# A change to a kernel

A Trainium2 kernel in raw Bass. Each change is traced through the code before it is run; then its result is given, and at the end why.

## The inputs

From the reference program:

~~~python
D_MODEL = 1024
BATCH = 1
SEQ = 2048
DEPTH = 1
DEC_BATCH = 8
DEC_SEQ = 16
PAST_LEN = 4096
CHUNK = 64
POOL_WINDOWS = (2, 4, 8, 16)
POOL_PAST = max(POOL_WINDOWS) - 1
POOL_WIDTH = D_MODEL // 4
POOL_GROUP = POOL_WIDTH // len(POOL_WINDOWS)
CONV_WIDTH = 3 * D_MODEL // 8
CONV_K = 31
SCONV_WIDTH = D_MODEL - POOL_WIDTH - CONV_WIDTH
SCONV_K = 3
MIX_WIDTH = POOL_WIDTH + CONV_WIDTH + SCONV_WIDTH
IN_WIDTH = POOL_WIDTH + 2 * CONV_WIDTH + 3 * SCONV_WIDTH
D_FF = -(-8 * D_MODEL // (3 * 256)) * 256
EPS = 1e-6
kernel_name = 'hybrid_pool_conv_streaming_step'
_drawn_inputs = setup_inputs
def setup_inputs(seed: int = 0) -> dict:
    key = jax.random.key(seed)
    ks = jax.random.split(key, 25)
    f32 = jnp.float32
    def nrm(k, shape, s):
        return jax.random.normal(k, shape, f32) * s
    D = D_MODEL
    return {
        'x_prompt': nrm(ks[0], (BATCH, SEQ, D), 1.0),
        'x_sample': nrm(ks[1], (DEC_BATCH, DEC_SEQ, D), 1.0),
        'c_prompt': nrm(ks[2], (BATCH, D), 1.0),
        'c_sample': nrm(ks[3], (DEC_BATCH, D), 1.0),
        'state_pool': nrm(ks[4], (DEPTH, DEC_BATCH, POOL_PAST, POOL_WIDTH), 1.0),
        'state_conv': nrm(ks[5], (DEPTH, DEC_BATCH, CONV_K - 1, CONV_WIDTH), 0.5),
        'state_sconv': nrm(ks[6], (DEPTH, DEC_BATCH, SCONV_K - 1, SCONV_WIDTH), 1.0),
        'w_ada': nrm(ks[7], (DEPTH, D, 6 * D), 0.5 * D ** -0.5),
        'b_ada': nrm(ks[8], (DEPTH, 6 * D), 0.02),
        'g_pre_mix': 1.0 + nrm(ks[9], (DEPTH, D), 0.05),
        'g_post_mix': 1.0 + nrm(ks[10], (DEPTH, D), 0.05),
        'g_pre_ffn': 1.0 + nrm(ks[11], (DEPTH, D), 0.05),
        'g_post_ffn': 1.0 + nrm(ks[12], (DEPTH, D), 0.05),
        'w_in': nrm(ks[13], (DEPTH, D, IN_WIDTH), D ** -0.5),
        'w_pool': nrm(ks[14], (DEPTH, len(POOL_WINDOWS), POOL_GROUP, POOL_GROUP), POOL_GROUP ** -0.5),
        's_pool': 1.0 + nrm(ks[15], (DEPTH, POOL_WIDTH), 0.05),
        'w_dw': nrm(ks[16], (DEPTH, CONV_K, CONV_WIDTH), CONV_K ** -0.5),
        'b_dw': nrm(ks[17], (DEPTH, CONV_WIDTH), 0.02),
        'ln_g': 1.0 + nrm(ks[18], (DEPTH, CONV_WIDTH), 0.05),
        'ln_b': nrm(ks[19], (DEPTH, CONV_WIDTH), 0.02),
        'w_sc': nrm(ks[20], (DEPTH, SCONV_K, SCONV_WIDTH), SCONV_K ** -0.5),
        'w_out': nrm(ks[21], (DEPTH, MIX_WIDTH, D), MIX_WIDTH ** -0.5),
        'w_gate': nrm(ks[22], (DEPTH, D, D_FF), D ** -0.5),
        'w_up': nrm(ks[23], (DEPTH, D, D_FF), D ** -0.5),
        'w_down': nrm(ks[24], (DEPTH, D_FF, D), D_FF ** -0.5),
    }
def setup_inputs(seed=0):
    import zlib
    import numpy as np
    out = dict(_drawn_inputs(seed))
    spreads = {}
    factors = {'g_post_mix': 3.474,
     'g_pre_ffn': 2.9,
     'g_post_ffn': 4.042,
     's_pool': 7.748,
     'b_dw': 8.0,
     'ln_g': 7.315,
     'ln_b': 37.401}
    for name, (base, spread) in spreads.items():
        noise = np.random.default_rng([zlib.crc32(name.encode()), seed]).standard_normal(out[name].shape)
        drawn = base * np.exp(spread * noise) if base else spread * noise
        out[name] = __import__('jax').numpy.asarray(drawn.astype(out[name].dtype))
    for name, factor in factors.items():
        out[name] = (out[name] * factor).astype(out[name].dtype)
    return out
~~~

## The kernel

This version passes the check below. Parts that the changes do not touch are left out, as marked.

~~~python
from contextlib import ExitStack
import concourse.bass as bass
from concourse import mybir
F32 = mybir.dt.float32
F32R = mybir.dt.float32r
BF16 = mybir.dt.bfloat16
ALU = mybir.AluOpType
ACT = mybir.ActivationFunctionType
P = 128
D = 1024
KD = D // P
T_SAMPLE, T_PROMPT = 128, 2048
SEQS, STEPS = 8, 16
TILES = (T_SAMPLE + T_PROMPT) // P
TB = 3
NT = [2, 3, 3, 3, 3, 3]
NB = len(NT)
T0 = [sum(NT[:b]) for b in range(NB)]
# ... lines 19 to 23 left out
ROWS = 1 + SEQS
C_PAD, STRIPS = 32, 4
BIAS = C_PAD * (STRIPS - 1) + ROWS
MOD_K = BIAS + 1
WINDOWS = (2, 4, 8, 16)
PAST = max(WINDOWS) - 1
NPOOL, NCONV, NSC = 2, 3, 3
TAPS, STAPS = 31, 3
HIST, SHIST = TAPS - 1, STAPS - 1
NMIX = NPOOL + NCONV + NSC
FF = 2816
WSUM = 512
NF = FF // P
ORDER = [("a", 0), ("g", 0), ("a", 1), ("g", 1), ("a", 2), ("g", 2), ("h", 0), ("c", 0), ("b", 0),
         ("h", 1), ("c", 1), ("b", 1), ("h", 2), ("c", 2), ("b", 2), ("x", 0), ("x", 1)]
NIN = len(ORDER)
# ... lines 40 to 46 left out
RING = 6
G_RING = 3
# ... lines 49 to 58 left out
STREAM = [("in", 0, j_) for j_ in range(NIN)]
# ... lines 60 to 74 left out
UNIT = {key: n for n, key in enumerate(STREAM)}
NORMS = [("M", 0), ("M", 1), ("F", 0)]
RES = [("mix", 0)]
for c_ in range(1, NB):
    if c_ + 1 < NB:
        NORMS.append(("M", c_ + 1))
    NORMS.append(("F", c_))
    RES += [("mix", c_), ("ffn", c_ - 1)]
# ... lines 83 to 94 stand in the diff
E_ONES, E_SELP, E_SELS, E_CNT = 0, P, 2 * P, 3 * P
E_FOLD = E_CNT + NPOOL * PAST
E_END = E_FOLD + ROWS
# ... lines 98 to 101 left out
        self.sem, self.n = sem, 0
# ... lines 103 to 106 left out
def norm(kind, b):
    return NORMS.index((kind, b))
def tiles_before_norm(q):
    return sum(NT[b] for _, b in NORMS[:q])
def loads_before_norm(q):
    return sum(NT[b] for kind, b in NORMS[:q] if kind == "M")
def tiles_before_res(r):
    return sum(NT[b] for _, b in RES[:r])
def tile_order(r):
# ... lines 116 to 122 stand in the diff
    return tiles_before_res(r + 1)
def evac_count(b, j):
    return NIN * b + j + 1
# ... lines 126 to 129 left out
def build(nc, x_all, c_all, consts, consts_a, cols, gpost, b_ada, w_ada, w_mix, w_pool, w_gu, w_dn,
# ... lines 131 to 133 left out
    with ctx:
        def sb(name, shape, dt=F32, scope=ctx, align=ALIGN):
            return scope.enter_context(nc.sbuf_tensor(name, shape, dt, align_bytes=align))
        def sem(name):
            return ctx.enter_context(nc.semaphore(name))
# ... lines 139 to 156 left out
        gate1 = sb("gate1", [P, D])
        gate2 = sb("gate2", [P, D])
        gate2_first = sb("gate2_first", [P, D])
        h_f = sb("h_f", [P, 2, N])
        xt = sb("xt", [P, TB, D])
        xr = sb("xr", [P, TB, D])
# ... lines 163 to 166 left out
        rstd_m = sb("rstd_m", [P, TB])
# ... lines 168 to 172 left out
        with ExitStack() as under:
# ... lines 174 to 181 left out
            gate1_first = sb("gate1_first", [P, D], scope=under)
# ... lines 183 to 188 left out
        ps = ctx.enter_context(nc.psum_tensor("ps", [P, 8, 512], F32))
# ... lines 190 to 204 left out
        res_landed = sem("res_landed")
        stored = sem("stored")
# ... lines 207 to 215 left out
        gates_made = sem("gates_made")
        w_hi = sem("w_hi")
        w_lo = sem("w_lo")
        w_used = sem("w_used")
# ... lines 220 to 222 left out
        t_full = sem("t_full")
# ... lines 224 to 227 left out
        evac_done = sem("evac_done")
# ... lines 229 to 241 left out
        y_lo_ready = sem("y_lo_ready")
        mix_ssq = sem("mix_ssq")
        mix_rstd = sem("mix_rstd")
# ... lines 245 to 250 stand in the diff
        g_lo_ready = sem("g_lo_ready")
        act_step = sem("act_step")
        vec_step = sem("vec_step")
# ... lines 254 to 256 left out
        y_v = y_all.rearrange("(n p) d -> p n d", p=P)
# ... lines 258 to 267 left out
        def y_low(i):
            kind, j = Y[i]
            return y_pr[:, SLOT[kind] + j, :]
        def y_high(i):
            if Y[i][0] == "g":
                return y_ws[:, Y[i][1], 0:N]
            kind, j = HIGH[Y[i]]
            return y_pr[:, SLOT[kind] + j, :]
        def sum_bank(r, t):
            return 0 if r == RES.index(("mix", NB - 1)) and t == 0 else 2 + 2 * t
# ... lines 278 to 283 stand in the diff
        def h_float(q, k):
            if NORMS[q][1] == 0:
                return (h_wait if q else h_first)[:, k, :]
# ... lines 287 to 291 left out
        def _(sp):
# ... lines 293 to 301 left out
            def load(*key):
                n = UNIT[key]
                if n >= RING:
                    sp.wait_ge(w_used, n - RING + 1)
# ... lines 306 to 308 left out
            def load_x(b):
                for t in range(NT[b]):
                    sp.dma_start(xt[:, t, :], x_v[:, T0[b] + t, :]).then_inc(x_landed, 16)
            def load_res(src, b):
                for t in range(NT[b]):
                    sp.dma_start(xr[:, t, :], src[:, T0[b] + t, :]).then_inc(res_landed, 16)
            def store(dst, kind, b):
                sp.wait_ge(res_tiles, res_all(RES.index((kind, b))))
                sp.dma_start(dst[:, T0[b]:T0[b] + NT[b], :], xr[:, 0:NT[b], :]).then_inc(stored, 16)
            def wait_stored(kind, b):
                sp.wait_ge(stored, 16 * (RES.index((kind, b)) + 1))
# ... lines 320 to 334 left out
            for j in range(NIN):
# ... lines 336 to 343 left out
                if j == 8:
                    sp.wait_ge(t_full, KD)
# ... lines 346 to 377 left out
            for c in range(NB):
                for k in range(NMIX):
                    load("out", c, k)
                    if c == 0 and k == 1:
                        sp.wait_ge(four_used, len(FOURS))
                        for i, dst in enumerate((gate1, gate2)):
                            sp.dma_start(dst[:, :], gpost[i:i + 1, :].to_broadcast([P, D])).then_inc(gpost_landed, 16)
                        load_res(x_v, 0)
                if c + 1 < NB:
                    for j in range(0 if c else EARLY, NIN):
# ... lines 388 to 392 left out
                        if j == 15 and c:
                            wait_stored("mix", c)
                            sp.wait_ge(xn_ready, norm("F", c) + 1)
                            load_res(x1_v, c - 1)
                if c:
                    for k in range(NF):
# ... lines 399 to 401 left out
                        if c == NB - 1 and k == 14:
                            wait_stored("mix", c)
                            sp.wait_ge(xn_ready, norm("F", c) + 1)
                            load_res(x1_v, c - 1)
                for m in range(NF):
                    for i in range(2):
                        load("gu", c, m, i)
                    if m == 4 and c + 2 < NB:
                        sp.wait_ge(t_full, KD * (norm("F", c) + 1))
                        if c:
                            sp.wait_ge(res_tiles, res_all(RES.index(("ffn", c - 1))))
# ... lines 413 to 415 left out
                    if m == 9:
                        if c:
                            wait_stored("ffn", c - 1)
                        else:
                            wait_stored("mix", 0)
                            sp.wait_ge(xn_ready, norm("F", 0) + 1)
                        load_res(*((x_v, c + 1) if c + 1 < NB else (x1_v, c)))
                    if m == 15 and c == NB - 2:
                        store_states(True)
# ... lines 425 to 441 stand in the diff
                    strip = C_PAD * (k % STRIPS)
                    out = ps[strip:strip + C_PAD, 2 + g, :].rearrange("p (a n) -> p a n", a=STRIPS)
                    last = nc.tensor.matmul(out, c_s[:, k, :], pre[:, STRIPS * g:STRIPS * g + STRIPS, k * P:(k + 1) * P],
                                            start=k < STRIPS, stop=k >= STRIPS, tile_position=(0, strip),
                                            skip_group_check=True)
                last.then_inc(pre_used, 1)
            def ada_units(f):
# ... lines 449 to 453 left out
                for h in range(2):
                    for i in range(STRIPS):
                        strip = C_PAD * i
                        last = nc.tensor.matmul(ps[strip:strip + C_PAD, 2 + 2 * ADA_PAIR[g] + h, :], c_s[:, k0 + i, :],
                                                four_place(f, i)[:, 512 * h:512 * h + 512], start=k0 == 0,
                                                stop=k0 + STRIPS == KD, tile_position=(0, strip), skip_group_check=True)
                last.then_inc(four_used, 1)
            def ada_columns(bank, ks):
                for i in range(2):
                    for n, k in enumerate(ks):
                        o = (i * len(ks) + n) * ROWS
                        last = mm(ps[:, bank, o:o + ROWS], mod[:, i, k * P:(k + 1) * P],
                                  con_a[0:MOD_K, E_FOLD:E_FOLD + ROWS], True, True)
                last.then_inc(cols_full, 1)
# ... lines 468 to 472 left out
            def gate_rows(i):
                e, row = E_SELP if i % 2 else E_SELS, PART_ROW[5 if i >= 2 else 2]
                pe.wait_ge(ada_read, PART_READ[5 if i >= 2 else 2])
                if i:
                    pe.wait_ge(gates_made, i)
                else:
                    pe.wait_ge(mod_ready, 2 * GROUPS + 2)
                for h in range(2):
                    last = mm(ps[:, 6 + h, :], con_a[0:MOD_K, e:e + P], mod[:, row, 512 * h:512 * h + 512], True, True)
                last.then_inc(gates_full, 1)
            def transposes(q, k):
# ... lines 484 to 496 stand in the diff
                    if wait_h:
                        pe.wait_ge(h_lo_ready, KD * q + k + 1)
# ... lines 499 to 504 stand in the diff
                pe.wait_ge(evac_done, evac_count(0, j - 2))
                pe.wait_ge(w_landed[n % RING], landed(n))
                for k in range(KD):
                    last = mm(ps[:, j % 2, 0:NT[0] * P], chan(raw[:, n % RING, :])[:, k, :], h_first[:, k, :],
                              k == 0, k == KD - 1)
# ... lines 510 to 516 stand in the diff
                elif b == 1:
                    pe.wait_ge(t_read, KD * (q + 1))
# ... lines 519 to 525 stand in the diff
                        s, c, bank = n % RING, slice(t * P, (t + 1) * P), sum_bank(r, t)
                        if first and before is not None:
                            before(t)
                        if t == tiles[0]:
                            pe.wait_ge(parts, count)
                            wait_split(n)
                        for st, mv, one, two in ((high, whi, first, False), (high, wlo, False, False),
                                                 (low, whi, False, end)):
                            for h in range(2):
                                w = slice(512 * h, 512 * h + 512)
# ... lines 536 to 548 stand in the diff
                        pe.wait_ge(silu_ready, ff_count(c - 1, NF - 1))
                        pe.wait_ge(g_ready, ff_count(c - 1, NF - 1))
# ... lines 551 to 557 stand in the diff
                for k in ks:
                    at = NF * b + k
                    units.append((UNIT["dn", b, k], g_hi[:, at % G_RING, :], g_lo[:, at % G_RING, :], k == 0, k == NF - 1,
# ... lines 561 to 567 stand in the diff
                by_rows(r, tile_order(r) if b == NB - 1 else range(NT[b]), units, before)
            def gate_up(b, m):
                q, w = norm("F", b), NT[b] * P
                for i in range(2):
                    n = UNIT["gu", b, m, i]
# ... lines 573 to 583 stand in the diff
                w = NT[b] * P
                out = ps[:, 2 + i, 0:w]
                if i < NPOOL:
# ... lines 587 to 590 left out
                    last = mm(out, w_pl[:, i, :], pslot("g", i)[:, 0:w], True, True)
                elif b and i == 2:
                    pe.wait_ge(z_summed, b)
                    last = mm(out, ones, pslot("g", 2)[:, 0:w], True, True)
                elif b:
                    pe.wait_ge(zsq_summed, b)
                    last = mm(out, ones, pslot("b", 0)[:, 0:w], True, True)
                elif i == 2:
                    pe.wait_ge(z_ready, NCONV * (b + 1))
                    for j in range(NCONV):
                        last = mm(out, ones, pslot("a", j)[:, 0:w], j == 0, j == NCONV - 1)
                else:
                    pe.wait_ge(zsq_ready, NCONV * (b + 1))
                    for j in range(NCONV):
                        last = mm(out, ones, pslot("b", j)[:, 0:w], j == 0, j == NCONV - 1)
                last.then_inc(stage_full, 1)
# ... lines 607 to 624 left out
            pe.wait_ge(evac_done, evac_count(0, NIN - 1))
# ... lines 626 to 644 left out
            for c in range(NB):
# ... lines 646 to 653 left out
                if c + 1 < NB:
                    for j in range(0 if c else EARLY, NIN):
# ... lines 656 to 659 left out
                        elif c == 0 and j == EARLY + 5:
                            gate_rows(3)
                        if c == 0:
                            for ch in F_AFTER.get(j, ()):
# ... lines 664 to 673 stand in the diff
                                pe.wait_ge(evac_done, evac_count(c + 1, NIN - 1))
# ... lines 675 to 684 stand in the diff
                down(NB - 1, [k])
            down(NB - 1, range(NF - G_RING, NF))
        @block.scalar
        def _(act):
# ... lines 689 to 692 left out
                nc.scalar.activation(whi[:, s, :], raw[:, s, :], ACT.Copy).then_inc(w_hi, 1)
            def ahead(*key):
# ... lines 695 to 701 stand in the diff
                        act.wait_ge(x_landed, 16 * (loads_before_norm(q) + NT[b]))
                    src = xt[:, t, :]
# ... lines 704 to 710 stand in the diff
                    .then_inc(x_ssq, 1)
            def x_normalise(q, t):
                kind, b = NORMS[q]
                if t == 0:
                    act.wait_ge(x_rstd, q + 1)
                    if kind == "F":
                        act.wait_ge(t_full, KD * q)
                src = xt if kind == "M" else xr
                i = nc.scalar.activation(xt[:, t, :], src[:, t, :], ACT.Copy, scale=rstd_x[:, t:t + 1])
                if t == NT[b] - 1:
# ... lines 721 to 729 stand in the diff
                        act.wait_ge(mix_ssq, tiles_before_res(r) + i)
                    nc.scalar.activation(junk[:, :], bank_pair(sum_bank(r, t)), ACT.Square, scale=D ** -0.5,
                                         accum_out=ssq_m[:, t:t + 1]).then_inc(mix_ssq, 1)
            def modulate(q, k):
                kind, b = NORMS[q]
                ph, w, c0 = int(kind == "F"), NT[b] * P, P if b == 0 else 0
# ... lines 736 to 739 left out
                act.wait_ge(t_full, KD * q + k + 1)
                if KD * q + k >= 2 and q != norm("F", 0):
# ... lines 742 to 744 left out
                nc.scalar.activation(h_float(q, k)[:, c0:w], ps[:, t_bank(q, k), c0:w], ACT.Identity,
                                     scale=shsc[:, 2 * ph + 1, k, 0:1], bias=shsc[:, 2 * ph, k, 0:1])\
                    .then_inc(t_read, 1)
# ... lines 748 to 753 stand in the diff
                w = NT[b] * P
                act.wait_ge(w_used, UNIT["in", b, j] + 1)
                src = ps[:, in_bank(b, j), 0:w]
# ... lines 757 to 759 left out
                elif b == 0:
# ... lines 761 to 766 left out
                i.then_inc(evac_done, 1)
# ... lines 768 to 777 left out
            def centred_squares(b):
                w = NT[b] * P
                for j in range(NCONV):
                    act.wait_ge(zc_ready, NCONV * b + j + 1)
                    nc.scalar.activation(pslot("b", j)[:, 0:w], pslot("a", j)[:, 0:w], ACT.Square).then_inc(zsq_ready, 1)
# ... lines 783 to 792 left out
            def y_split(b, i):
# ... lines 794 to 802 left out
                nc.scalar.activation(y_high(i)[:, 0:w], pslot(kind, c)[:, 0:w], ACT.Copy).then_inc(y_hi_ready, 1)
# ... lines 804 to 812 left out
            def hidden_high(b, k):
                at = NF * b + k
                act.wait_ge(g_ready, at + 1)
                if at >= G_RING:
                    b0, k0 = divmod(at - G_RING, NF)
                    act.wait_ge(w_used, UNIT["dn", b0, k0] + 1)
                w = NT[b] * P
                nc.scalar.activation(g_hi[:, at % G_RING, 0:w], g_f[:, k, 0:w], ACT.Copy).then_inc(g_hi_ready, 1)
# ... lines 821 to 827 left out
            def ada_out(g):
                act.wait_ge(four_used, FOURS.index(2 * g + 1) + 1)
# ... lines 830 to 865 left out
            for j in range(3):
                ahead("in", 1, j)
# ... lines 868 to 871 left out
            for c in range(NPOOL):
                pooled_out(0, c)
# ... lines 874 to 882 stand in the diff
            conformer_out(0)
            ahead("in", 1, 5)
            evacuate(1, 5)
            for c in range(NB):
                for k in range(NMIX):
                    ahead("out", c, k)
                    if 0 < c < NB - 1:
                        for ch in CHUNKS_AFTER.get(k, []):
                            modulate(norm("M", c + 1), ch)
                            h_split(norm("M", c + 1), ch)
                    elif c and k >= NMIX - G_RING:
                        hidden_high(c - 1, k - (NMIX - G_RING))
                if c + 1 < NB:
                    j0 = 0 if c else EARLY
                    for j in range(j0, NIN):
# ... lines 898 to 903 stand in the diff
                                modulate(norm("F", 0), ch)
                        if j == j0 + 3:
                            for t in range(NT[c]):
                                x_square(norm("F", c), t)
                        if j == j0 + 5:
                            for t in range(NT[c]):
# ... lines 910 to 929 stand in the diff
                        if k >= 6 and k % 2 == 0 and ch < KD:
                            modulate(norm("F", c), ch)
                            h_split(norm("F", c), ch)
                for m in range(NF):
                    if c and m == 0:
                        mix_squares("ffn", c - 1)
                    for i in range(2):
                        ahead("gu", c, m, i)
                    act.wait_ge(w_used, UNIT["gu", c, m, 0] + 1)
# ... lines 939 to 946 left out
                    if c + 2 < NB and m == 11:
                        for t in range(NT[c + 2]):
                            x_normalise(norm("M", c + 2), t)
                    if c + 1 < NB:
                        s = STATS_AT[c]
                        if m == s:
                            for i in range(NPOOL):
                                pooled_out(c + 1, i)
                            mean_out(c + 1)
                            for i in range(NY1):
# ... lines 957 to 965 stand in the diff
            for k in range(NF):
                if k + 4 < NF:
                    ahead("dn", NB - 1, k)
                if k + 2 < NF:
                    hidden_high(NB - 1, k + 2)
            mix_squares("ffn", NB - 1)
        @block.gpsimd
        def _(pool):
# ... lines 974 to 983 left out
            def x_rstds(kind, b):
                q = norm(kind, b)
                pool.wait_ge(x_ssq, tiles_before_norm(q + 1))
                rstd(ssq_x, rstd_x, 0, NT[b], x_rstd)
# ... lines 988 to 993 stand in the diff
                    for i, t in enumerate(order[1:]):
                        pool.wait_ge(mix_ssq, tiles_before_res(r) + i + 2)
                        rstd(ssq_m, rstd_m, t, t + 1, mix_rstd)
                else:
                    pool.wait_ge(mix_ssq, res_all(r))
                    lo, hi = min(order[1:]), max(order[1:])
                    if hi - lo == len(order) - 2:
# ... lines 1001 to 1018 left out
        def _(dve):
# ... lines 1020 to 1023 left out
            tt = nc.vector.tensor_tensor
            stt = nc.vector.scalar_tensor_tensor
            def seqs(ap):
                return ap.rearrange("p (s t) -> p s t", s=SEQS)
            def low(n):
                s = n % RING
                dve.wait_ge(w_hi, splits(n))
                tt(wlo[:, s, :], raw[:, s, :], whi[:, s, :].bitcast(F32), ALU.subtract).then_inc(w_lo, 1)
            def ahead(*key):
                n = UNIT[key] + LEAD
                if n < TOTAL and not whole(n):
                    low(n)
            def columns(i, bank, ks):
# ... lines 1037 to 1041 left out
                stt(shsc[:, 2 * i + 1, at, :], src[:, 1, :, :], 1.0,
                    col[:, g0:g0 + n].unsqueeze(2).to_broadcast([P, n, ROWS]), ALU.add, ALU.mult).then_inc(mod_ready, 1)
            def gate(i, bank):
                dve.wait_ge(gates_full, i + 1)
                src = ps[:, bank:bank + 2, :].rearrange("p a n -> p (a n)")
                dst, by = ((gate1_first, gate1), (gate1, gate1), (gate2_first, gate2), (gate2, gate2))[i]
                tt(dst[:, :], src, by[:, :], ALU.mult).then_inc(gates_made, 1)
            def modulate_samples(q, k):
# ... lines 1050 to 1052 left out
                dve.wait_ge(t_full, KD * q + k + 1)
# ... lines 1054 to 1060 left out
            def h_rest(q, k):
                w = NT[NORMS[q][1]] * P
                dve.wait_ge(h_hi_ready, KD * q + k + 1)
                tt(h_lo[:, k, 0:w], h_float(q, k)[:, 0:w], h_hi[:, k, 0:w].bitcast(F32), ALU.subtract)\
                    .then_inc(h_lo_ready, 1)
            def hidden_low(b, k):
                at, w = NF * b + k, NT[b] * P
# ... lines 1068 to 1095 stand in the diff
                w = NT[b] * P
                np_ = w - c0
                pc = slice(c0, w)
                def raw_in(kind, j):
                    if b == 1 and (kind, j) in ORDER[:EARLY]:
                        return early[:, ORDER.index((kind, j)), :]
# ... lines 1102 to 1112 left out
                def glu(j):
                    dve.wait_ge(evac_done, evac_count(b, ORDER.index(("g", j))))
# ... lines 1115 to 1125 left out
                def tap(j, k, at):
# ... lines 1127 to 1129 left out
                    elif k == TAPS - 1:
                        z = tokens("a", j)
                        if b == 1:
                            dve.wait_ge(w_used, UNIT["out", 0, NMIX - 1] + 1)
# ... lines 1134 to 1144 left out
                def short_conv(j):
                    dve.wait_ge(evac_done, evac_count(b, ORDER.index(("b", j))))
# ... lines 1147 to 1163 left out
                    tt(h, c, g, ALU.mult).then_inc(yc_ready, 1)
# ... lines 1165 to 1184 left out
                def pooling(c):
                    dve.wait_ge(evac_done, evac_count(b, ORDER.index(("x", c))))
# ... lines 1187 to 1266 left out
            def add_three(b, kind, into, done):
# ... lines 1268 to 1270 left out
                tt(into, into, x2, ALU.add).then_inc(done, 1)
            def sum_z(b):
                dve.wait_ge(z_ready, NCONV * (b + 1))
                dve.wait_ge(evac_done, evac_count(b, NIN - 1))
# ... lines 1275 to 1278 left out
            def centre(b):
                w = NT[b] * P
                dve.wait_ge(stage_read, stage(b, 2))
                for j in range(NCONV):
                    z = pslot("a", j)[:, 0:w]
                    tt(z, z, pslot("g", 2)[:, 0:w], ALU.subtract).then_inc(zc_ready, 1)
            def y_rest(b, i0, i1):
                w = NT[b] * P
                for i in range(i0, i1):
                    dve.wait_ge(y_hi_ready, NMIX * b + i + 1)
                    tt(y_low(i)[:, 0:w], pslot(*Y[i])[:, 0:w], y_high(i)[:, 0:w].bitcast(F32), ALU.subtract)\
                        .then_inc(y_lo_ready, 1)
            def normalise(b):
# ... lines 1292 to 1298 left out
                for j in range(NCONV):
                    z = pslot("a", j)[:, 0:w]
                    tt(z, z, r, ALU.mult).then_inc(zn_ready, 1)
# ... lines 1302 to 1318 left out
            for j in range(NIN):
                if j >= RING - LEAD:
                    ahead("in", 0, j)
                    advance(mixer, IN_FIRST)
            for k in range(KD):
                h_rest(1, k)
# ... lines 1325 to 1334 stand in the diff
            mixer = mixing(1)
            advance(mixer, 5)
            normalise(0)
            ahead("in", 1, 4)
# ... lines 1339 to 1344 left out
            for c in range(NB):
# ... lines 1346 to 1356 left out
                if c + 1 < NB:
                    j0 = 0 if c else EARLY
                    for j in range(j0, NIN):
# ... lines 1360 to 1367 left out
                        first, count = IN_PROJ[c + 1]
                        if j >= first and j != j0 + 1:
                            advance(mixer, count)
                        if c and j >= NIN - 2:
                            hidden_low(c - 1, j - (NIN - 2))
                if c == 0:
                    for ch in range(KD):
# ... lines 1375 to 1385 stand in the diff
                        if c + 1 < NB:
                            advance(mixer, IN_DOWN)
                for m in range(NF):
                    if c and m == 0:
                        residual("ffn", c - 1)
                    for i in range(2):
                        ahead("gu", c, m, i)
                    if c + 1 < NB:
# ... lines 1394 to 1396 left out
                        elif m == s - 1:
                            finish(mixer)
                            sum_z(c + 1)
                        elif m == s + 1:
                            centre(c + 1)
# ... lines 1402 to 1410 stand in the diff
                        dve.wait_ge(states_stored, 48)
                    dve.wait_ge(silu_ready, ff_count(c, m))
                    dve.wait_ge(w_used, UNIT["gu", c, m, 1] + 1)
                    tt(g_f[:, m, 0:w], ps[:, gu_bank(m, 1), 0:w], s_buf[:, m % 2, 0:w], ALU.mult).then_inc(g_ready, 1)
                    if c + 1 == NB and m >= NF - 2:
                        hidden_low(c, m - (NF - 2))
            for k in range(NF):
                if k + 4 < NF:
# ... lines 1419 to 1425 stand in the diff
           w_gate, w_up, w_down):
    import numpy as np
# ... lines 1428 to 1431 left out
    def channel_cols(a):
        n, ch = a.shape
# ... lines 1434 to 1469 left out
    def state_cols(a):
        bb, rows, ch = a.shape
# ... lines 1472 to 1494 left out
~~~

## The check

Each version is built for the chip and then run in the instruction-level simulator with its race detector on. The run must end, and the outputs must be finite and agree with the reference within bounds. A version can fail by a data race, a semaphore race, a deadlock, NaN or inf, wrong values, a read of memory that it has not written, or a refusal by the build. The simulator fills memory that was never written with NaN and refuses most reads of bytes that still belong to an earlier tile.

## Change 1, to the kernel above

~~~diff
--- before.py
+++ after.py
@@ -83,12 +83,13 @@
 RES.append(("ffn", NB - 1))
 CHUNKS_AFTER = {0: [0, 1], 1: [2], 2: [3], 3: [4], 4: [5], 5: [6], 6: [7]}
 STATS_AT = [14, 8, 8, 8, 8]
+VAR_BEHIND = [4, 3, 3, 3, 3]
 IN_FIRST, IN_BETWEEN, IN_EARLY, IN_OUT = 7, 1, 10, 2
 IN_PROJ = [None, (6, 4), (5, 3), (5, 3), (5, 3), (5, 3)]
 IN_DOWN = 3
 IN_GATE_UP = [5, 5, 5, 5, 5]
 HEAD = 8
-F_AFTER = {13: (0, 1), 14: (2, 3), 15: (4, 5), 16: (6, 7)}
+F_AFTER = {12: (0, 1), 13: (2, 3), 14: (4, 5), 15: (6, 7)}
 ADA_PAIR = (0, 1, 0, 0, 1, 1)
 C_ID, C_EPS, C_NHALF = 0, P, P + TB
 C_END = C_NHALF + TB
@@ -116,7 +117,10 @@
     kind, b = RES[r]
     if NT[b] == 2:
         return [0, 1]
-    return [2, 0, 1] if kind == "ffn" else [1, 2, 0] if b == NB - 1 else [0, 1, 2]
+    return [2, 0, 1] if kind == "ffn" else [1, 0, 2] if b == NB - 1 else [0, 1, 2]
+BY_TILE = [RES.index(("mix", NB - 1)), len(RES) - 1]
+def tile_ends(r, i):
+    return (NT[NB - 1] - 1) * BY_TILE.index(r) + i + 1
 def res_tile(r, t):
     return tiles_before_res(r) + tile_order(r).index(t) + 1
 def res_all(r):
@@ -245,6 +249,8 @@
         mix_read = sem("mix_read")
         tile_done = sem("tile_done")
         res_tiles = sem("res_tiles")
+        last_half = sem("last_half")
+        h_free = sem("h_free")
         silu_ready = sem("silu_ready")
         g_ready = sem("g_ready")
         g_hi_ready = sem("g_hi_ready")
@@ -278,6 +284,8 @@
         def bank_pair(bank):
             return ps[:, bank:bank + 2, :].rearrange("p a n -> p (a n)")
         def in_bank(b, j):
+            if b == 1 and j == NIN - 1:
+                return 4
             return j % 2 + (2 if b == 0 and j < 2 else 0)
         def t_bank(q, k):
             return k % 2 + (2 if q == norm("F", 0) else 0)
@@ -425,17 +433,25 @@
             for k in range(NF):
                 load("dn", NB - 1, k)
             r = RES.index(("ffn", NB - 1))
-            for t in tile_order(r):
+            for t in tile_order(r)[:-1]:
                 sp.wait_ge(res_tiles, res_tile(r, t))
                 sp.dma_start(y_v[:, T0[NB - 1] + t, :], xr[:, t, :]).then_inc(stored, 16)
+            t = tile_order(r)[-1]
+            sp.wait_ge(last_half, 1)
+            sp.dma_start(y_v[:, T0[NB - 1] + t, 0:512], xr[:, t, 0:512]).then_inc(stored, 16)
+            sp.wait_ge(res_tiles, res_tile(r, t))
+            sp.dma_start(y_v[:, T0[NB - 1] + t, 512:D], xr[:, t, 512:D]).then_inc(stored, 16)
             sp.wait_ge(states_stored, 16 * 6)
-            sp.wait_ge(stored, 16 * (len(RES) - 1 + NT[NB - 1]))
+            sp.wait_ge(stored, 16 * (len(RES) + NT[NB - 1]))
         @block.tensor
         def _(pe):
             def mm(out, lhsT, rhs, start, stop):
                 return nc.tensor.matmul(out, lhsT, rhs, start=start, stop=stop, skip_group_check=True)
             def wait_split(n):
                 pe.wait_ge(w_lo, splits(n))
+            def wait_sums_read(count):
+                pe.wait_ge(mix_ssq, count)
+                pe.wait_ge(mix_read, count)
             def ada_group(g):
                 pe.wait_ge(pre_landed[g], 16 * STRIPS)
                 for k in range(KD):
@@ -484,13 +500,13 @@
                 if k == 0:
                     pe.wait_ge(xn_ready, q + 1)
                 if q == norm("F", 0) and k < 2:
-                    pe.wait_ge(mix_read, res_all(0))
+                    wait_sums_read(res_all(0))
                 if k >= 2:
                     pe.wait_ge(t_read, KD * q + k - 1)
                 for t in range(NT[NORMS[q][1]]):
                     last = nc.tensor.transpose(ps[:, t_bank(q, k), t * P:(t + 1) * P], xt[:, t, k * P:(k + 1) * P], ident)
                 last.then_inc(t_full, 1)
-            def by_columns(n, out, q, w, wait_h):
+            def by_columns(n, out, q, w, wait_h, free=False):
                 s = n % RING
                 w_h, w_l = chan(whi[:, s, :]), chan(wlo[:, s, :])
                 for k in range(KD):
@@ -499,6 +515,8 @@
                     mm(out, w_h[:, k, :], h_hi[:, k, 0:w], k == 0, False)
                     mm(out, w_h[:, k, :], h_lo[:, k, 0:w], False, False)
                     last = mm(out, w_l[:, k, :], h_hi[:, k, 0:w], False, k == KD - 1)
+                    if free and k < KD - 1:
+                        last.then_inc(h_free, 1)
                 last.then_inc(w_used, 1)
             def project_whole(j):
                 n = UNIT["in", 0, j]
@@ -510,7 +528,9 @@
                 last.then_inc(w_used, 1)
             def project(b, j):
                 n, q, w = UNIT["in", b, j], norm("M", b), NT[b] * P
-                if j >= 2:
+                if in_bank(b, j) == 4:
+                    wait_sums_read(res_all(0))
+                elif j >= 2:
                     pe.wait_ge(evac_done, evac_count(b, j - 2))
                 elif b == 0:
                     pe.wait_ge(ada_read, j + 1)
@@ -519,7 +539,7 @@
                 else:
                     pe.wait_ge(t_read, KD * q + KD - 1 + j)
                 wait_split(n)
-                by_columns(n, ps[:, in_bank(b, j), 0:w], q, w, j == 0)
+                by_columns(n, ps[:, in_bank(b, j), 0:w], q, w, j == 0, b == 1 and j == NIN - 1)
             def by_rows(r, tiles, units, before=None):
                 for t in tiles:
                     for n, high, low, first, end, parts, count in units:
@@ -536,13 +556,13 @@
                                 last = mm(ps[:, bank + h, :], st[:, c], mv[:, s, w], one, two)
                         if t == tiles[-1]:
                             last.then_inc(w_used, 1)
-                        elif end and r == len(RES) - 1:
+                        elif end and r in BY_TILE:
                             last.then_inc(tile_done, 1)
             def mix_out(c, k):
                 n, r = UNIT["out", c, k], RES.index(("mix", c))
                 def before(t):
                     if r and t < NT[RES[r - 1][1]]:
-                        pe.wait_ge(mix_read, res_tile(r - 1, t))
+                        wait_sums_read(res_tile(r - 1, t))
                     if c == 0:
                         pe.wait_ge(*((stage_read, stage(0, 1 + 2 * t)) if t < 2 else (gates_made, 2)))
                     if c and t == TB - 1:
@@ -551,7 +571,7 @@
                     elif c == NB - 1 and t == 0:
                         pe.wait_ge(silu_ready, ff_count(c - 1, NF - 2))
                         pe.wait_ge(g_ready, ff_count(c - 1, NF - 2))
-                by_rows(r, range(NT[c]), [(n, y_high(k), y_low(k), k == 0, k == NMIX - 1, y_lo_ready, NMIX * c + k + 1)],
+                by_rows(r, tile_order(r), [(n, y_high(k), y_low(k), k == 0, k == NMIX - 1, y_lo_ready, NMIX * c + k + 1)],
                         before)
             def down(b, ks):
                 r, units = RES.index(("ffn", b)), []
@@ -561,7 +581,7 @@
                                   g_lo_ready, at + 1))
                 def before(t):
                     if t < NT[RES[r - 1][1]] and sum_bank(r - 1, t) == sum_bank(r, t):
-                        pe.wait_ge(mix_read, res_tile(r - 1, t))
+                        wait_sums_read(res_tile(r - 1, t))
                     if t == TB - 1:
                         pe.wait_ge(silu_ready, ff_count(b, NF - 1))
                         pe.wait_ge(g_ready, ff_count(b, NF - 1))
@@ -573,11 +593,11 @@
                     if m >= 2:
                         pe.wait_ge(g_ready if i else silu_ready, ff_count(b, m - 2))
                     elif m == 0 and b == 0:
-                        pe.wait_ge(evac_done, evac_count(1, NIN - 1))
+                        pe.wait_ge(evac_done, evac_count(1, NIN - 2))
                     elif m == 0:
                         pe.wait_ge(t_read, KD * q + KD - 1 + i)
                     elif i == 0:
-                        pe.wait_ge(mix_read, res_tile(RES.index(("ffn", b - 1)), NT[b - 1] - 1) if b else res_all(0))
+                        wait_sums_read(res_tile(RES.index(("ffn", b - 1)), NT[b - 1] - 1) if b else res_all(0))
                     wait_split(n)
                     by_columns(n, ps[:, gu_bank(m, i), 0:w], q, w, m == 0 and i == 0)
             def statistics(b, i):
@@ -664,10 +684,7 @@
                                 transposes(norm("F", 0), ch)
                 if c:
                     for k in range(NF):
-                        if c < NB - 1 or k >= G_RING:
-                            down(c - 1, [k])
-                        elif k == 0:
-                            down(c - 1, range(G_RING))
+                        down(c - 1, [k])
                         ch = (k - 6) // 2
                         if k >= 6 and k % 2 == 0 and ch < KD:
                             if ch == 0 and c + 1 < NB:
@@ -675,10 +692,10 @@
                             transposes(norm("F", c), ch)
                 for m in range(NF):
                     if c + 1 < NB and m == STATS_AT[c]:
-                        pe.wait_ge(mix_read, res_all(RES.index(("ffn", c - 1)) if c else 0))
+                        wait_sums_read(res_all(RES.index(("ffn", c - 1)) if c else 0))
                         for i in range(3):
                             statistics(c + 1, i)
-                    if c + 1 < NB and m == STATS_AT[c] + 3:
+                    if c + 1 < NB and m == STATS_AT[c] + VAR_BEHIND[c]:
                         statistics(c + 1, 3)
                     gate_up(c, m)
             for k in range(NF - G_RING):
@@ -695,7 +712,7 @@
                 n = UNIT[key] + LEAD
                 if n < TOTAL and not whole(n):
                     high(n)
-            def x_square(q, t):
+            def x_square(q, t, i=None):
                 kind, b = NORMS[q]
                 if kind == "M":
                     if t == 0:
@@ -704,7 +721,7 @@
                 else:
                     act.wait_ge(res_tiles, res_tile(RES.index(("mix", b)), t))
                     src = xr[:, t, :]
-                before = tiles_before_norm(q) + t
+                before = tiles_before_norm(q) + (t if i is None else i)
                 if before:
                     act.wait_ge(x_ssq, before)
                 nc.scalar.activation(junk[:, :], src, ACT.Square, scale=D ** -0.5, accum_out=ssq_x[:, t:t + 1])\
@@ -721,9 +738,11 @@
                     i.then_inc(xn_ready, 1)
             def mix_squares(kind, b):
                 r = RES.index((kind, b))
+                if r:
+                    act.wait_ge(mix_rstd, 2 * r)
                 for i, t in enumerate(tile_order(r)):
-                    if r == len(RES) - 1 and i < NT[b] - 1:
-                        act.wait_ge(tile_done, i + 1)
+                    if r in BY_TILE and i < NT[b] - 1:
+                        act.wait_ge(tile_done, tile_ends(r, i))
                     else:
                         act.wait_ge(w_used, UNIT[("out", b, NMIX - 1) if kind == "mix" else ("dn", b, NF - 1)] + 1)
                     if tiles_before_res(r) + i:
@@ -748,6 +767,8 @@
             def h_split(q, k):
                 w = NT[NORMS[q][1]] * P
                 act.wait_ge(t_read, KD * q + k + 1)
+                if q == norm("F", 0):
+                    act.wait_ge(*((h_free, k + 1) if k < KD - 1 else (w_used, UNIT["in", 1, NIN - 1] + 1)))
                 nc.scalar.activation(h_hi[:, k, 0:w], h_float(q, k)[:, 0:w], ACT.Copy).then_inc(h_hi_ready, 1)
             def evacuate(b, j):
                 kind, c = ORDER[j]
@@ -874,9 +895,9 @@
             mean_out(0)
             for i in range(NY1):
                 y_split(0, i)
+            centred_squares(0)
             ahead("in", 1, 3)
             evacuate(1, 3)
-            centred_squares(0)
             var_out(0)
             ahead("in", 1, 4)
             evacuate(1, 4)
@@ -898,6 +919,9 @@
                         ahead("in", c + 1, j)
                         if j == j0:
                             mix_squares("mix", c)
+                        if c == 0 and j == NIN - 1:
+                            for ch in range(KD):
+                                h_split(norm("F", 0), ch)
                         evacuate(c + 1, j)
                         if c == 0:
                             for ch in F_AFTER.get(j, ()):
@@ -910,20 +934,17 @@
                                 x_normalise(norm("F", c), t)
                         if c and j >= NIN - 2:
                             hidden_high(c - 1, j - (NIN - 2))
-                if c == 0:
-                    for ch in range(KD):
-                        h_split(norm("F", 0), ch)
-                else:
+                if c:
                     if c + 1 == NB:
                         mix_squares("mix", c)
                     for k in range(NF):
                         ahead("dn", c - 1, k)
                         if k + 2 < NF and (k or c < NB - 1):
                             hidden_high(c - 1, k + 2)
-                        if c + 1 == NB and k == 0:
-                            for t in range(NT[c]):
-                                x_square(norm("F", c), t)
                         if c + 1 == NB and k == 2:
+                            for i, t in enumerate(tile_order(RES.index(("mix", c)))):
+                                x_square(norm("F", c), t, i)
+                        if c + 1 == NB and k == 4:
                             for t in range(NT[c]):
                                 x_normalise(norm("F", c), t)
                         ch = (k - 6) // 2
@@ -957,9 +978,9 @@
                                 y_split(c + 1, i)
                         elif m == s + 2:
                             centred_squares(c + 1)
-                        elif m == s + 3:
+                        elif m == s + VAR_BEHIND[c]:
                             var_out(c + 1)
-                        elif m == s + 5:
+                        elif m == s + VAR_BEHIND[c] + 2:
                             conformer_out(c + 1)
                     elif m >= NF - 2:
                         hidden_high(c, m - (NF - 2))
@@ -988,6 +1009,8 @@
             def mix_rstds(kind, b):
                 r = RES.index((kind, b))
                 order = tile_order(r)
+                if r:
+                    pool.wait_ge(res_tiles, tiles_before_res(r))
                 pool.wait_ge(mix_ssq, tiles_before_res(r) + 1)
                 rstd(ssq_m, rstd_m, order[0], order[0] + 1, mix_rstd)
                 if r == len(RES) - 1:
@@ -1068,28 +1091,42 @@
                 s = at % G_RING
                 dve.wait_ge(g_hi_ready, at + 1)
                 tt(g_lo[:, s, 0:w], g_f[:, k, 0:w], g_hi[:, s, 0:w].bitcast(F32), ALU.subtract).then_inc(g_lo_ready, 1)
+            def weigh(kind, b, i):
+                r = RES.index((kind, b))
+                t = tile_order(r)[i]
+                if i == 0:
+                    c = b if kind == "mix" else b + 1
+                    dve.wait_ge(t_full, KD * (norm("F", c) + (kind == "ffn")) if c < NB else KD * len(NORMS))
+                if r in BY_TILE and i < NT[b] - 1:
+                    dve.wait_ge(tile_done, tile_ends(r, i))
+                else:
+                    dve.wait_ge(w_used, UNIT[("out", b, NMIX - 1) if kind == "mix" else ("dn", b, NF - 1)] + 1)
+                by = (gate1_first if kind == "mix" else gate2_first) if b == 0 and t == 0 else \
+                    (gate1 if kind == "mix" else gate2)
+                if r == 0 and i == 0:
+                    dve.wait_ge(gates_made, 2)
+                tt(xt[:, t, :], bank_pair(sum_bank(r, t)), by[:, :], ALU.mult).then_inc(mix_read, 1)
+            def join(kind, b, i):
+                r = RES.index((kind, b))
+                t = tile_order(r)[i]
+                if i == 0:
+                    dve.wait_ge(res_landed, 16 * res_all(r))
+                if i < 2 or r == len(RES) - 1:
+                    dve.wait_ge(mix_rstd, 2 * r + 1 + i)
+                dve.wait_ge(mix_read, res_tile(r, t))
+                if r == len(RES) - 1 and i == NT[b] - 1:
+                    stt(xr[:, t, 0:512], xt[:, t, 0:512], rstd_m[:, t:t + 1], xr[:, t, 0:512], ALU.mult, ALU.add)\
+                        .then_inc(last_half, 1)
+                    stt(xr[:, t, 512:D], xt[:, t, 512:D], rstd_m[:, t:t + 1], xr[:, t, 512:D], ALU.mult, ALU.add)\
+                        .then_inc(res_tiles, 1)
+                else:
+                    stt(xr[:, t, :], xt[:, t, :], rstd_m[:, t:t + 1], xr[:, t, :], ALU.mult, ALU.add)\
+                        .then_inc(res_tiles, 1)
             def residual(kind, b):
-                r = RES.index((kind, b))
-                order = tile_order(r)
-                c = b if kind == "mix" else b + 1
-                dve.wait_ge(t_full, KD * (norm("F", c) + (kind == "ffn")) if c < NB else KD * len(NORMS))
-                def scaled(i, t):
-                    if i < 2 or r == len(RES) - 1:
-                        dve.wait_ge(mix_rstd, 2 * r + 1 + i)
-                    by = (gate1_first if kind == "mix" else gate2_first) if b == 0 and t == 0 else \
-                        (gate1 if kind == "mix" else gate2)
-                    stt(xt[:, t, :], bank_pair(sum_bank(r, t)), rstd_m[:, t:t + 1], by[:, :], ALU.mult, ALU.mult)\
-                        .then_inc(mix_read, 1)
-                scaled(0, order[0])
-                for i, t in enumerate(order):
-                    if i + 1 < len(order) and r < len(RES) - 1:
-                        scaled(i + 1, order[i + 1])
-                    if i == 0:
-                        dve.wait_ge(res_landed, 16 * res_all(r))
-                    dve.wait_ge(mix_read, res_tile(r, t))
-                    tt(xr[:, t, :], xt[:, t, :], xr[:, t, :], ALU.add).then_inc(res_tiles, 1)
-                    if i + 1 < len(order) and r == len(RES) - 1:
-                        scaled(i + 1, order[i + 1])
+                for i in range(NT[b]):
+                    weigh(kind, b, i)
+                for i in range(NT[b]):
+                    join(kind, b, i)
             def mixing(b):
                 first = b == 0
                 c0 = P if first else 0
@@ -1325,10 +1362,11 @@
                 advance(mixer, IN_BETWEEN)
                 if k == 3:
                     columns(1, 7, range(KD))
-            for j in range(3):
+            for j in range(2):
                 ahead("in", 1, j)
                 advance(mixer, IN_EARLY)
             finish(mixer)
+            ahead("in", 1, 2)
             centre(0)
             y_rest(0, 0, NY1)
             ahead("in", 1, 3)
@@ -1375,11 +1413,14 @@
                         h_rest(norm("F", 0), ch)
                 else:
                     if c + 1 == NB:
-                        residual("mix", c)
+                        for i in range(NT[c]):
+                            weigh("mix", c, i)
                     for k in range(NF):
                         ahead("dn", c - 1, k)
                         if k + 2 < NF and (k or c < NB - 1):
                             hidden_low(c - 1, k + 2)
+                        if c + 1 == NB and k < NT[c]:
+                            join("mix", c, k)
                         ch = (k - 6) // 2
                         if k >= 6 and k % 2 == 0 and ch < KD:
                             h_rest(norm("F", c), ch)
@@ -1402,9 +1443,9 @@
                             y_rest(c + 1, 0, NY1)
                         elif m == s + 2:
                             sum_squares(c + 1)
-                        elif m == s + 4:
+                        elif m == s + VAR_BEHIND[c] + 1:
                             normalise(c + 1)
-                        elif m == s + 6:
+                        elif m == s + VAR_BEHIND[c] + 3:
                             y_rest(c + 1, NY1, NMIX)
                     w = NT[c] * P
                     if c == 0 and m == 0:
@@ -1419,7 +1460,9 @@
                     ahead("dn", NB - 1, k)
                 if k + 2 < NF:
                     hidden_low(NB - 1, k + 2)
-            residual("ffn", NB - 1)
+            for i in range(NT[NB - 1]):
+                weigh("ffn", NB - 1, i)
+                join("ffn", NB - 1, i)
 def kernel(x_prompt, x_sample, c_prompt, c_sample, state_pool, state_conv, state_sconv,
            w_ada, b_ada, g_pre_mix, g_post_mix, g_pre_ffn, g_post_ffn,
            w_in, w_pool, s_pool, w_dw, b_dw, ln_g, ln_b, w_sc, w_out,
~~~

### Trace

1. Hunks in order.
- Constants: `VAR_BEHIND` is added, `F_AFTER` starts at 12, and the last mix order becomes [1, 0, 2]. `BY_TILE` and `tile_ends` are new.
- Semaphores `last_half` and `h_free` are new. `in_bank(1, 16)` is 4.
- SP stores the last tile in two halves.
- PE: `wait_sums_read` waits on `mix_ssq` and `mix_read`. `by_columns` increments `h_free`. `tile_done` serves two residuals. `mix_out` follows `tile_order`, `down` is called per k, and the m=0 gate wait is one evacuation lower.
- ACT: `mix_squares` waits on `mix_rstd`. `h_split` of F0 waits on `h_free` and moves to j=16. `centred_squares(0)` is earlier, and the last `x_square`/`x_normalise` move to k=2 and k=4.
- Pool: `mix_rstds` waits on `res_tiles`.
- DVE: `residual` splits into `weigh` (PSUM × gate → `xt`) and `join` (`xt` × rstd + `xr`). `ahead("in", 1, 2)` moves.

2. Residual numbers. RES is mix0, mix1, ffn0, mix2, ffn1, ..., mix5, ffn4, ffn5, so mix5 is 9, ffn4 is 10 and ffn5 is 11. `BY_TILE` is [9, 11]. In mix5 at k=7, `end` is true and tiles 1 and 0 raise `tile_done` to 1 and 2; tile 2 raises `w_used`. In the last `down`, tiles 2 and 0 raise it to 3 and 4. `tile_ends` gives 1, 2 and 3, 4. The two users match.

3. Does the new order break Pool's grouping? `order[1:]` was [2, 0] and is [0, 2]. The min and max are unchanged, `hi - lo` is 2 against 1, and the same branch is taken. That branch's body is left out. `join` waits for 2r+1 and 2r+2, the counts that `scaled` used.

4. Statistics buffers. `weigh` no longer keeps `rstd_m` busy, but `join` does. Pool waits `res_tiles, tiles_before_res(r)` before the next write, which covers every earlier join. `ssq_m` is overwritten by ACT only after `mix_rstd, 2 * r`. Residual 0 has two tiles and two increments, so residual 1 sees 2. Both reuses are ordered.

5. PSUM reuse by PE. Previously `mix_read` implied the square, since DVE waited for rstd. Now it does not. Each PE site that waited on `mix_read` calls `wait_sums_read`. Both counters rise once per tile in the same order, so one count serves. For ffn4: t=0 moves from bank 0 to 2 and needs no wait on mix5; t=1 waits for the first tile of mix5, t=2 for the third. Mix5's banks 0 and 1 are next written by F5 transposes behind `xn_ready`, which follows all joins and ACT's squares.

6. Do ACT and DVE now read a sum bank together? `mix_squares` reads `bank_pair(sum_bank(r, t))` after `w_used` or `tile_done`; `weigh` reads the same pair after the same event. For the ffn residuals and mix5: Nothing orders one before the other; formerly `mix_rstd` did. No bytes change under either read, so there is no data hazard. The Trainium skill's PSUM page does say that a ScalarE read against a VectorE read of one bank and quadrant collides on silicon. Whether the simulator's detector reports two reads is not shown. This stays open as the main risk.

7. `xt` lifetime. `weigh` i=0 waits on `t_full`: for mix0, 8·2 = 16, both M0 and M1 transposed. For ffn c-1 the count includes F c; for ffn5 it is all norms. `join` waits for `res_tile(r, t)` on `mix_read`, closing the same-engine read-after-write. `load_x(c+2)` waits for `res_tiles` of ffn c-1, so DMA does not overwrite weighed sums. `weigh` of residual 0 reads the gates after `gates_made` 2.

8. Bank 4 for `project(1, 16)`. Its last holder is mix0 tile 1, in banks 4 and 5. `wait_sums_read(res_all(0))` requires 2 and 2. The next writer is `statistics(1, 2)`, behind `z_summed`, and `sum_z` waits `evac_count(b, NIN - 1)`. Gate unit m=0 of block 0 uses banks vacated by j=14 and j=15, and waits for `evac_count(1, NIN - 2)`. The body of `gu_bank` is left out; the waits agree with banks 0 and 1.

9. F0 split. `modulate` finishes all eight chunks by j=15. At j=16, `h_split` k=0 waits `h_free` 1, raised by the last of PE's three matmuls on chunk 0; k=6 waits for 7, and k=7 waits for `w_used`. PE can run the projection because its weight split was issued ahead and it needs only residual 0. ACT evacuates 16 afterwards. DVE may wait on evacuation 16, but no split depends on that wait. No cycle appears. `h_lo` is written after `h_hi_ready`, so it is covered also. The storage of `h_wait` is left out.

10. F_AFTER from 12. F0 chunks 0 and 1 follow j=12; ACT normalises at j=11. Chunk k=2 needs `t_read` 17, given by modulation after evacuation 12. The sequence advances.

11. Last block. ACT k=1 and k=2 make hidden units 3 and 4, then square tiles 1, 0, 2 with `x_ssq` offsets 0, 1, 2. DVE joins at k=0, 1, 2 in that same order. At k=4 ACT makes unit 6 before normalising, so PE reaches k=6. Its three mix sums are weighed before the k loop, so `down(4, [0])` cannot wait for later DVE work.

12. Statistics offsets. For c=0: squares 16, variance 18, `normalise` 19, conformer 20, rest 21, and NF-1 is 21. For c=1: 8, 10, 11, 12, 13, 14. None falls beyond the loop. `centred_squares(0)` waits on `zc_ready`, and `centre(0)` needs `mean_out(0)`, issued earlier on ACT. DVE moves only one `ahead` past `finish`; the early PE order is left out.

13. Output. `join` i=2 of ffn5 writes columns 0:512 and 512:1024 on `last_half` and `res_tiles`. SP waits for each. Stores are 11 + 2 + 2 = 15, and len(RES)+3 is 15. Multiplying by rstd after the gate changes only rounding. The new operands are one PSUM input plus SBUF for `tt`, and SBUF with a [P,1] scalar for `stt`, both legal on VectorE.

14. Weighing. Values, counters and buffer reuse hold on the printed lines. The riskiest new access is `weigh` reading sums that ACT still squares; PE's overwrite is closed by `pe.wait_ge(mix_ssq, count)` in `wait_sums_read`. The read-read overlap is the likeliest failure, as a bank conflict, if the detector counts reads. The forecast leans to a pass.

Verdict before the run: it passes the check (chance of passing: 62 in 100).

### Result

The version failed with a data race.

~~~text
PsumBankConflict: PSUM bank conflict (core 0): DVE READ(ps) and the earlier Activation READ(ps) both use PSUM bank 2, partitions 0-31, and nothing orders them: the earlier instruction is Activation instruction #384 and engine DVE is only synchronized with Activation instructions through #383.
Prior Instruction I-15778 : ACT Activation wait:S[mix_ssq]>=5 out=[dt.bfloat16@junk_set:[[1024, 128], [1, 1024]], dt.float32@ssq_m_set:[[3, 128], [1, 1]]] in=[dt.float32@ps_set+1024:[[4096, 128], [1, 1024]], 0, 0.03125, 0] func=ActivationFunctionType.Square  update:S[mix_ssq]++1
Current Instruction I-19560 : DVE TensorTensor wait:S[w_used]>=133 out=[dt.float32@xt_set:[[3072, 128], [1, 1024]]] in=[dt.float32@ps_set+1024:[[4096, 128], [1, 1024]], dt.float32@gate2_first_set:[[1024, 128], [1, 1024]]] op=AluOpType.mult  update:S[mix_read]++1
~~~

## Trying a fix

Step 6 found it: Activation #384, the square behind `mix_ssq` 5, and DVE's `weigh` of ffn0 tile 0 both read bank 2. `weigh` must wait for its tile's `mix_ssq` increment, `res_tile(r, t)`; placed there, one wait covers every residual and still spares `mix_rstd`.

~~~diff
--- before.py
+++ after.py
@@ -1106,4 +1106,5 @@
                 if r == 0 and i == 0:
                     dve.wait_ge(gates_made, 2)
+                dve.wait_ge(mix_ssq, res_tile(r, t))
                 tt(xt[:, t, :], bank_pair(sum_bank(r, t)), by[:, :], ALU.mult).then_inc(mix_read, 1)
             def join(kind, b, i):
~~~

ACT raises `mix_ssq` once per tile in `tile_order`, so the wait places every weighing after the square of its own banks; ffn0 tile 0 waits for 6. The squares need only `mix_rstd` of earlier residuals, which the old `scaled` also implied, so no cycle shows. The main risk is a second fault hidden by this one, in bank 4, the early F0 split or the last block, where some bodies are left out. Chance of passing: 82 in 100.

The patched version passed the check.

The run confirms that ordering each weighing after its tile's square clears the reported conflict, and that none of the faults the forecast feared showed; the patched version was not run on a chip. The patch cures the fault and gives up `weigh` overlapping the same tile's square. "The squares need only `mix_rstd`" is false: `mix_squares` also waits on `tile_done` or `w_used`, and on earlier `mix_ssq` increments.

## Why change 1 failed

The deciding rule is in the message and in the Trainium skill's PSUM page: two engines on one bank and quadrant must be ordered, reads included. Before the change, `scaled` waited on `mix_rstd`, which Pool raises only after waiting on `mix_ssq`, so the square came first; the change moved that wait into `join`, after the PSUM read. The page measured this pairing raising `PSUM_COLLISION`, mostly with wrong data. A chip would be harmed if the reads overlap (not run).

The trace in hindsight. Step 6 stood at the fault: "Nothing orders one before the other; formerly `mix_rstd` did." It then wrote "so there is no data hazard" and left the matter open, on the ground that the detector's treatment of two reads was not shown. The PSUM page it cited counts reads against reads, and that page was available before the run.

Step 14 named this overlap the likeliest failure and still leaned to a pass, although printed lines established it: the same bank pair, the same release event, and no cross wait. Its `pe.wait_ge(mix_ssq, count)` in `wait_sums_read` protects against PE's overwrite, not ACT against DVE. Step 5 noticed that `mix_read` no longer implied the square, but asked only what PE needed from it. In the patched version `mix_read` implies it again. The counts in steps 2, 12 and 13 hold.

To carry over. When a change drops or moves a wait that ordered two engines' accesses to PSUM, check each pair of engines again by bank and quadrant. A read against a read there counts as a conflict, and a wait added for TensorE's overwrite does not order ScalarE and VectorE.
